# A change to a kernel

A Trainium2 kernel in raw Bass for eight cores. Each change is traced through the code before it is run; then its result is given, and at the end why.

## The inputs

From the reference program:

~~~python
D_MODEL = 1024
BATCH = 1
SEQ = 1024
DEPTH = 1
HEAD_DIM = 64
N_Q_HEADS = 8
N_KV_HEADS = 2
GROUP = N_Q_HEADS // N_KV_HEADS
WINDOW = 128
BLOCK = 128
ATTN_WIDTH = N_Q_HEADS * HEAD_DIM
KV_WIDTH = N_KV_HEADS * HEAD_DIM
CONV_WIDTH_CH = 512
CONV_TAPS = 3
MIX_WIDTH = ATTN_WIDTH + CONV_WIDTH_CH
IN_WIDTH = ATTN_WIDTH + 2 * KV_WIDTH + 3 * CONV_WIDTH_CH
D_FF = 2816
EPS = 1e-6
NEG_INF = -1e30
kernel_name = "hybrid_swa_sink_shortconv_convffn"
_drawn_inputs = setup_inputs
def setup_inputs(seed: int = 0) -> dict:
    key = jax.random.key(seed)
    ks = jax.random.split(key, 16)
    f = jnp.float32
    L = DEPTH
    def gain(k, n):
        return jnp.ones((L, n), f) + 0.05 * jax.random.normal(k, (L, n), f)
    return {
        "x": jax.random.normal(ks[0], (BATCH, SEQ, D_MODEL), f),
        "attn_norm_w": gain(ks[1], D_MODEL),
        "w_in": jax.random.normal(ks[2], (L, D_MODEL, IN_WIDTH), f) * D_MODEL ** -0.5,
        "q_norm_w": gain(ks[3], HEAD_DIM),
        "k_norm_w": gain(ks[4], HEAD_DIM),
        "sinks": 0.5 * jax.random.normal(ks[5], (L, N_Q_HEADS), f),
        "conv_mix_w": jax.random.normal(ks[6], (L, CONV_TAPS, CONV_WIDTH_CH), f) * CONV_TAPS ** -0.5,
        "attn_out_norm_w": gain(ks[7], ATTN_WIDTH),
        "conv_out_norm_w": gain(ks[8], CONV_WIDTH_CH),
        "w_out": jax.random.normal(ks[9], (L, MIX_WIDTH, D_MODEL), f) * MIX_WIDTH ** -0.5,
        "ffn_norm_w": gain(ks[10], D_MODEL),
        "w_up": jax.random.normal(ks[11], (L, D_MODEL, 2 * D_FF), f) * D_MODEL ** -0.5,
        "ffn_conv_w": jax.random.normal(ks[12], (L, CONV_TAPS, 2 * D_FF), f) * CONV_TAPS ** -0.5,
        "w_down": jax.random.normal(ks[13], (L, D_FF, D_MODEL), f) * D_FF ** -0.5,
    }
def setup_inputs(seed=0):
    import zlib
    import numpy as np
    out = dict(_drawn_inputs(seed))
    spreads = {}
    factors = {'sinks': 8.0}
    for name, (base, spread) in spreads.items():
        noise = np.random.default_rng([zlib.crc32(name.encode()), seed]).standard_normal(out[name].shape)
        drawn = base * np.exp(spread * noise) if base else spread * noise
        out[name] = __import__('jax').numpy.asarray(drawn.astype(out[name].dtype))
    for name, factor in factors.items():
        out[name] = (out[name] * factor).astype(out[name].dtype)
    return out
~~~

## The kernel

This version passes the check below. Parts that the changes do not touch are left out, as marked.

~~~python
import numpy as np
import concourse.bass as bass
from concourse import mybir
from contextlib import ExitStack
P = 128
CORES = 8
F32 = mybir.dt.float32
F32R = mybir.dt.float32r
ALU = mybir.AluOpType
ACT = mybir.ActivationFunctionType
D = 1024
SEQ = 1024
OWN = SEQ // CORES
HD = 64
NQ = 8
NKV = 2
GROUP = NQ // NKV
WINDOW = 128
CONV = 512
FF = 2816
TAPS = 3
EPS = 1e-6
NEG = -1e30
KT = D // P
NC = CONV // P
NF = FF // P
LOOK = TAPS - 1
FW = OWN + LOOK
CW = OWN + 2 * LOOK
BACK = LOOK + WINDOW - 1
KW = OWN + BACK
F0 = KW - FW
C0 = KW - CW
G_X = 0
G_F = G_X + KT
G_Q = G_F + KT
G_K = G_Q + 1
G_A = G_K + 1
G_C = G_A + GROUP
T_MIX = G_C + NC
T_FF = T_MIX + NC * TAPS
SINK = T_FF + 2 * NF * TAPS
SINK_H = SINK + NQ
NCOEF = SINK_H + NKV
IDENT = 0
MASK = IDENT + P
MASK_H = MASK + 2 * P
NCONST = MASK_H + BACK
TILE_K, TILE_V, TILE_Q, TILE_C = 0, 1, 2, 2 + GROUP
N_IN = TILE_C + 3 * NC
N_OUT = KT
TILE_OUT = N_IN
TILE_UP = TILE_OUT + N_OUT
CHUNK = 2 * KT * P
SLOTS = 8
OUT_PARTS = [slice(0, 512), slice(512, 768), slice(768, D)]
LAG = 2
RING = LAG + 2
def chunk_order():
    order = [("tiles", t) for t in range(0, TILE_UP, 2)]
    for i in range(NF // 2):
        order += [("tiles", TILE_UP + 4 * i), ("tiles", TILE_UP + 4 * i + 2), ("down", 2 * i)]
    return order
ORDER = chunk_order()
CHUNK_OF = {key: n for n, key in enumerate(ORDER)}
def build(nc):
    x_in_d = nc.dram_tensor("x_cols", (P, KT, KW), F32, kind="ExternalInput").ap()
    coef_d = nc.dram_tensor("coef", (P, NCOEF), F32, kind="ExternalInput").ap()
    const_d = nc.dram_tensor("const", (P, NCONST), F32, kind="ExternalInput").ap()
    w_d = nc.dram_tensor("weights", (len(ORDER), P, CHUNK), F32, kind="ExternalInput").ap()
    out_d = nc.dram_tensor("out_rows", (OWN, D), F32, kind="ExternalOutput").ap()
    with ExitStack() as ctx:
        def sem(name):
            return ctx.enter_context(nc.semaphore(name))
        def sbuf(name, shape, dt=F32):
            return ctx.enter_context(nc.sbuf_tensor(name, shape, dt))
        ring = [sbuf(f"ring{i}", [P, CHUNK]) for i in range(SLOTS)]
        coef = sbuf("coef_sb", [P, NCOEF])
        const = sbuf("const_sb", [P, NCONST])
        ones = sbuf("ones", [P, P])
        head_ones = sbuf("head_ones", [P, P])
        eps = sbuf("eps", [P, 1])
        q_gain = sbuf("q_gain", [P, 1])
        xT = sbuf("xT", [P, KT, KW])
        xg = sbuf("xg", [P, KT, KW])
        xsq = sbuf("xsq", [P, KT, KW])
        x_sum = sbuf("x_sum", [P, KW])
        ln_x = sbuf("ln_x", [P, KW])
        r_x = sbuf("r_x", [P, KW])
        r_xx = sbuf("r_xx", [P, KW])
        k_raw = sbuf("k_raw", [P, KW])
        k_sq = sbuf("k_sq", [P, KW])
        vT = sbuf("vT", [P, KW])
        v_tok = sbuf("v_tok", [P, 3, P])
        q_raw = sbuf("q_raw", [P, GROUP, FW])
        q_sq = sbuf("q_sq", [P, GROUP, FW])
        ln_k = sbuf("ln_k", [P, KW])
        r_k = sbuf("r_k", [P, KW])
        ln_q = sbuf("ln_q", [P, GROUP, FW])
        r_q = sbuf("r_q", [P, GROUP, FW])
        kn = sbuf("kn", [P, KW])
        qn = sbuf("qn", [P, GROUP, FW])
        qn_h = sbuf("qn_h", [P, LOOK * GROUP])
        prob = sbuf("prob", [P, NQ, 2 * P])
        probT = sbuf("probT", [P, 4, GROUP * P])
        mx = sbuf("mx", [P, NQ])
        top = sbuf("top", [P, NQ])
        negm = sbuf("negm", [P, NQ])
# ... lines 109 to 113 left out
        HR = LOOK * GROUP
# ... lines 115 to 138 left out
        x1 = sbuf("x1", [P, KT, FW])
        x1g = sbuf("x1g", [P, KT, FW])
# ... lines 141 to 143 left out
        r_f = sbuf("r_f", [P, FW])
        z = sbuf("z", [P, 2, FW])
        acc_g = sbuf("acc_g", [P, 2, OWN])
        acc_u = sbuf("acc_u", [P, 2, OWN])
        silu_g = sbuf("silu_g", [P, 2, OWN])
        gated = sbuf("gated", [P, 2, OWN])
        act_hi = sbuf("act_hi", [P, RING, OWN], F32R)
        act_lo = sbuf("act_lo", [P, RING, OWN], F32R)
        wd_hi = sbuf("wd_hi", [P, RING, D], F32R)
        wd_lo = sbuf("wd_lo", [P, RING, D], F32R)
        out_sb = prob[:, :, :].rearrange("p h s -> p (h s)")[:, 0:D]
        ident = const[:, IDENT:IDENT + P]
        bank = [ctx.enter_context(nc.psum_tensor(f"bank{i}", [P, 512], F32)) for i in range(8)]
        PROJ = bank[0:3]
        SC = bank[3:7]
        MISC = bank[7]
        PV = [SC[0], SC[2]]
        OUT_BANK = [3, 4, 7, 0, 1, 2, 3, 4]
        UP = bank[0:5]
        SUM_F = bank[5]
        DOWN = bank[6:8]
        TURNED_UP = 4
        TURNED = [UP[(2 * NF - 1 - TURNED_UP) % len(UP)], SUM_F]
        slot_in = [sem(f"slot_in{i}") for i in range(SLOTS)]
        k_tile_in = [sem(f"k_tile_in{i}") for i in range(2)]
        x_in = [sem(f"x_in{i}") for i in range(KT // 2)]
# ... lines 170 to 182 left out
        tile_done = sem("tile_done")
# ... lines 184 to 214 left out
        mix_conv_out = sem("mix_conv_out")
        x1_out = sem("x1_out")
        x1_gained = sem("x1_gained")
        x1_squared = sem("x1_squared")
        x1_added = sem("x1_added")
        x1_summed = sem("x1_summed")
        x1_ln = sem("x1_ln")
        x1_rms = sem("x1_rms")
        z_out = sem("z_out")
        ff_chain = sem("ff_chain")
        silu_out = sem("silu_out")
        gated_out = sem("gated_out")
        act_hi_out = sem("act_hi_out")
        act_lo_out = sem("act_lo_out")
        wd_hi_out = sem("wd_hi_out")
        wd_lo_out = sem("wd_lo_out")
        down_done = sem("down_done")
        out_done = sem("out_done")
        x1_turned = sem("x1_turned")
        residual_out = sem("residual_out")
        out_copied = [sem(f"out_copied{n}") for n in range(len(OUT_PARTS))]
        def col(c):
            return coef[:, c:c + 1]
        def loaded(key):
            n = CHUNK_OF[key]
            return ring[n % SLOTS], slot_in[n % SLOTS], 16 * (n // SLOTS + 1)
        def conv_tile(j, part):
            return TILE_C + 3 * j + part
        block = ctx.enter_context(nc.Block())
        @block.sync
        def _(sp):
            quarter = CHUNK // 4
            for i in range(2):
                sp.dma_start(xT[:, 4 * i:4 * i + 2, :], x_in_d[:, 4 * i:4 * i + 2, :]).then_inc(x_in[2 * i], 16)
                part = slice(i * quarter, (i + 1) * quarter)
                sp.dma_start(ring[0][:, part], w_d[0][:, part]).then_inc(k_tile_in[i], 16)
            sp.dma_start(ring[0][:, 2 * quarter:CHUNK], w_d[0][:, 2 * quarter:CHUNK]).then_inc(slot_in[0], 16)
            sp.dma_start(const[:, :], const_d).then_inc(const_in, 16)
            for n in range(1, len(ORDER)):
                if n >= SLOTS:
                    kind, first = ORDER[n - SLOTS]
                    if kind == "tiles":
                        sp.wait_ge(tile_done, first + 2)
                    else:
                        sp.wait_ge(wd_hi_out, first + 2)
                        sp.wait_ge(wd_lo_out, first + 2)
                sp.dma_start(ring[n % SLOTS][:, :], w_d[n]).then_inc(slot_in[n % SLOTS], 16)
            for n in (1, 2):
                sp.wait_ge(out_copied[n], 1)
                sp.dma_start(out_d[:, OUT_PARTS[n]], out_sb[:, OUT_PARTS[n]]).then_inc(out_stored, 16)
            sp.wait_ge(out_stored, 16 * len(OUT_PARTS))
        @block.gpsimd
        def _(pool):
            pool.memset(eps[:, :], EPS)
            pool.memset(head_ones[:, :], 0.0).then_inc(set_up, 1)
            pool.wait_ge(set_up, 1)
            for h in range(2):
                pool.memset(head_ones[HD * h:HD * (h + 1), HD * h:HD * (h + 1)], 1.0).then_inc(set_up, 1)
            def add_attn_squares(g):
                pool.wait_ge(attn_squared, g + 1)
                pool.tensor_tensor(a_pair[:, g, :], a_sq[:, 2 * g, :], a_sq[:, 2 * g + 1, :], ALU.add).then_inc(attn_added, 1)
            for j in range(1, NC):
                if j == NC - 2:
                    for g in range(2):
                        add_attn_squares(g)
                pool.wait_ge(y_squared, j + 1)
                if j >= 2:
                    pool.wait_ge(y_added, j - 1)
                before = y_sq[:, 0, :] if j == 1 else y_sum[:, :]
                pool.tensor_tensor(y_sum[:, :], before, y_sq[:, j, :], ALU.add).then_inc(y_added, 1)
            for m in range(KT):
                pool.wait_ge(x1_out, m + 1)
                pool.tensor_tensor(x1_sq[:, m, :], x1[:, m, :], x1[:, m, :], ALU.mult).then_inc(x1_squared, 1)
                if m == 0:
                    continue
                pool.wait_ge(x1_squared, m + 1)
                if m >= 2:
                    pool.wait_ge(x1_added, m - 1)
                before = x1_sq[:, 0, :] if m == 1 else x1_sum[:, :]
                pool.tensor_tensor(x1_sum[:, :], before, x1_sq[:, m, :], ALU.add).then_inc(x1_added, 1)
            for f in range(NF):
                src, _, _ = loaded(("down", f - f % 2))
                pool.wait_ge(wd_hi_out, f + 1)
                pool.tensor_tensor(wd_lo[:, f % RING, :], src[:, (f % 2) * D:(f % 2 + 1) * D],
                                  wd_hi[:, f % RING, :].bitcast(F32), ALU.subtract).then_inc(wd_lo_out, 1)
        @block.scalar
        def _(act):
            act.dma_start(coef[:, :], coef_d).then_inc(coef_in, 16)
# ... lines 303 to 305 left out
            def rsqrt_ln(dst, total, width, done):
                act.activation(dst, total, ACT.Ln, bias=eps[:, 0:1], scale=1.0 / width).then_inc(done, 1)
            def rsqrt_exp(dst, ln, done):
                act.activation(dst, ln, ACT.Exp, scale=-0.5).then_inc(done, 1)
# ... lines 310 to 335 left out
            def probT_copy(f):
                act.wait_ge(prob_turned, f + 1)
                act.activation(probT[:, f, :], SC[f][:, :], ACT.Copy).then_inc(probT_out, 1)
# ... lines 339 to 358 left out
            def attn_copy(g):
                act.wait_ge(pv_done[g], 1)
                act.activation(aT[:, 2 * g:2 * g + 2, LOOK:FW], PV[g][:, 0:2 * P].rearrange("p (j t) -> p j t", t=OWN),
                               ACT.Copy).then_inc(attn_out, 1)
            def attn_square(g):
                act.wait_ge(attn_out, g + 2)
                act.activation(a_sq[:, 2 * g:2 * g + 2, :], aT[:, 2 * g:2 * g + 2, :], ACT.Square).then_inc(attn_squared, 1)
# ... lines 366 to 375 left out
            rsqrt_ln(ln_a[:, :], SC[1][:, 0:FW], NQ * HD, attn_ln)
            act.wait_ge(attn_ln, 1)
            rsqrt_exp(r_a[:, :], ln_a[:, :], attn_rms)
            act.wait_ge(conv_chain, 5 * NC)
            act.activation(y_sq[:, NC - 1, :], y[:, NC - 1, :], ACT.Square).then_inc(y_squared, 1)
            act.wait_ge(y_summed, 1)
            rsqrt_ln(ln_c[:, :], SC[3][:, 0:FW], CONV, y_ln)
            act.wait_ge(y_ln, 1)
            rsqrt_exp(r_c[:, :], ln_c[:, :], y_rms)
            for m in range(KT):
                act.wait_ge(x1_out, m + 1)
                act.activation(x1g[:, m, :], x1[:, m, :], ACT.Copy, scale=col(G_F + m)).then_inc(x1_gained, 1)
            act.wait_ge(x1_summed, 1)
            rsqrt_ln(ln_f[:, :], SUM_F[:, 0:FW], D, x1_ln)
            act.wait_ge(x1_ln, 1)
            rsqrt_exp(r_f[:, :], ln_f[:, :], x1_rms)
            def round_down(f):
                src, came, value = loaded(("down", f - f % 2))
                act.wait_ge(came, value)
                if f >= RING:
                    act.wait_ge(down_done, f - RING + 1)
                act.activation(wd_hi[:, f % RING, :], src[:, (f % 2) * D:(f % 2 + 1) * D],
                               ACT.Copy).then_inc(wd_hi_out, 1)
            round_down(0)
            for f in range(NF):
                if f < NF - 1:
                    round_down(f + 1)
                act.wait_ge(ff_chain, 6 * f + 3)
                if f >= 2:
                    act.wait_ge(gated_out, f - 1)
                act.activation(silu_g[:, f % 2, :], acc_g[:, f % 2, :], ACT.Silu).then_inc(silu_out, 1)
                act.wait_ge(gated_out, f + 1)
                act.activation(act_hi[:, f % RING, :], gated[:, f % 2, :], ACT.Copy).then_inc(act_hi_out, 1)
            for n in range(2):
                act.wait_ge(x1_turned, n + 1)
                act.activation(out_sb[:, n * 512:(n + 1) * 512], TURNED[n][:, :], ACT.Copy).then_inc(residual_out, 1)
            act.wait_ge(out_copied[0], 1)
            act.dma_start(out_d[:, OUT_PARTS[0]], out_sb[:, OUT_PARTS[0]]).then_inc(out_stored, 16)
        @block.tensor
        def _(pe):
            def product(out, key, t, rhs, first=0, last=KT, before=None):
                w, came, value = loaded(key)
                in_parts = key == ("tiles", 0) and t == 0
                if not in_parts:
                    pe.wait_ge(came, value)
                for k in range(first, last):
                    if in_parts and k % (KT // 2) == 0:
                        pe.wait_ge(k_tile_in[k // (KT // 2)], 16)
                    if before:
                        before(k)
                    mm = pe.matmul(out, w[:, (t * KT + k) * P:(t * KT + k + 1) * P], rhs(k),
                                   start=k == 0, stop=k == KT - 1)
                return mm
            def project(n, between=None):
                start = F0 if TILE_Q <= n < TILE_C or (n >= TILE_C and (n - TILE_C) % 3 == 2) else \
                    C0 if n >= TILE_C else 0
                if n >= 3:
                    pe.wait_ge(proj_read, n - 2)
                def before(k):
                    if n == 0:
                        pe.wait_ge(x_gained, k + 1)
                    if between:
                        between(k)
                product(PROJ[n % 3][:, 0:KW - start], ("tiles", n - n % 2), n % 2,
                        lambda k: xg[:, k, start:KW], before=before).then_inc(tile_done, 1)
            def turn(g):
                pe.wait_ge(divided, g + 1)
                for s in range(2):
                    for i in range(4):
                        mm = pe.transpose(SC[2 * g + s][:, i * P:(i + 1) * P],
                                          prob[:, 4 * g + i, s * P:(s + 1) * P], ident)
                    mm.then_inc(prob_turned, 1)
            def attend(g):
                pe.wait_ge(probT_out, 2 * g + 2)
                for s in range(2):
                    for kv in range(NKV):
                        rows = slice(HD * kv, HD * (kv + 1))
                        mm = pe.matmul(PV[g][rows, 0:2 * P], v_tok[:, 1 + s, rows],
                                       probT[:, 2 * g + s, 2 * kv * P:2 * (kv + 1) * P], start=s == 0, stop=s == 1)
                mm.then_inc(pv_done[g], 1)
# ... lines 456 to 459 left out
            def sum_squares(k):
                if k == 1:
                    pe.wait_ge(x_added, KT // 2)
                    pe.matmul(MISC[:, 0:KW], ones[:, :], x_sum[:, :], start=True, stop=True).then_inc(x_summed, 1)
# ... lines 464 to 493 left out
            def score_back(kv):
                rows = slice(HD * kv, HD * (kv + 1))
                pe.matmul(MISC[0:HR, kv * BACK:(kv + 1) * BACK], qn_h[rows, :], kn[rows, 0:BACK],
                          start=True, stop=True).then_inc(scores_done, 1)
            def score_other_back(k):
                if k == 2:
                    pe.wait_ge(scores_done, 3)
                    score_back(1)
# ... lines 502 to 532 left out
            def mixer(m, first, last):
                return product(bank[OUT_BANK[m]][:, 0:FW], ("tiles", TILE_OUT + m - m % 2), m % 2,
                               lambda k: mix[:, k, :], first, last)
            AHEAD = 6
# ... lines 537 to 547 left out
            for m in range(AHEAD, KT):
                pe.wait_ge(x1_out, m - AHEAD + 1)
                mixer(m, 0, KT).then_inc(tile_done, 1)
            def up(n):
                if n >= len(UP):
                    pe.wait_ge(z_out, n - len(UP) + 1)
                def gained(k):
                    if n == 0:
                        pe.wait_ge(x1_gained, k + 1 if k < KT - 1 else KT)
                if n == 0:
                    pe.wait_ge(x1_out, AHEAD)
                product(UP[n % len(UP)][:, 0:FW], ("tiles", TILE_UP + n - n % 2), n % 2, lambda k: x1g[:, k, :],
                        before=gained).then_inc(tile_done, 1)
            def down(f, halves=(0, 1)):
                pe.wait_ge(act_lo_out, f + 1)
                pe.wait_ge(wd_lo_out, f + 1)
                r = f % RING
                for n in halves:
                    cols = slice(n * 512, (n + 1) * 512)
                    for i, (a, w) in enumerate(((act_hi, wd_hi), (act_hi, wd_lo), (act_lo, wd_hi))):
                        mm = pe.matmul(DOWN[n][:, :], a[:, r, :], w[:, r, cols], start=f == 0 and i == 0,
                                       stop=f == NF - 1 and i == 2)
                    if f == NF - 1:
                        mm.then_inc(out_done, 1)
                    elif n == 1:
                        mm.then_inc(down_done, 1)
            def turn_mixed():
                for n in range(2):
                    if n == 0:
                        pe.wait_ge(z_out, 2 * NF - TURNED_UP)
                    for i in range(KT // 2):
                        mm = pe.transpose(TURNED[n][:, i * P:(i + 1) * P], x1[:, KT // 2 * n + i, LOOK:FW], ident)
                    mm.then_inc(x1_turned, 1)
            for f in range(NF):
                up(2 * f)
                if f == 0:
                    pe.wait_ge(x1_added, KT - 1)
                    pe.matmul(SUM_F[:, 0:FW], ones[:, :], x1_sum[:, :], start=True, stop=True).then_inc(x1_summed, 1)
                up(2 * f + 1)
                if f >= LAG:
                    down(f - LAG)
            turn_mixed()
            for n in range(2):
                for f in range(NF - LAG, NF):
                    down(f, (n,))
        @block.vector
        def _(dve):
            dve.memset(ones[:, :], 1.0).then_inc(ones_set, 1)
            dve.wait_ge(coef_in, 16)
            def add_x_squares(i):
                dve.wait_ge(x_squared, i + 1)
                if i >= 2:
                    dve.wait_ge(x_added, i - 1)
                dve.tensor_tensor(xsq[:, 0:2, :], xsq[:, 0:2, :], xsq[:, 2 * i:2 * i + 2, :], ALU.add).then_inc(x_added, 1)
# ... lines 602 to 613 left out
            def take(n, dst, factor):
                dve.wait_ge(tile_done, n + 1)
                src = PROJ[n % 3][:, 0:factor.free_size()]
                dve.tensor_tensor(dst, src, factor, ALU.mult).then_inc(proj_read, 1)
            def take_c(j):
                if j == 0:
                    dve.wait_ge(rxx_out, 1)
                take(conv_tile(j, 0), c_sb[:, j % 2, :], r_xx[:, C0:KW])
            def take_u(j):
                dve.wait_ge(proj_read, conv_tile(j, 0) + 1)
                take(conv_tile(j, 1), cu[:, j % 2, :], c_sb[:, j % 2, :])
            def convolve(j):
                taps = [col(T_MIX + TAPS * j + i) for i in range(TAPS)]
                acc, src = cacc[:, j % 2, :], cu[:, j % 2, :]
                dve.wait_ge(proj_read, conv_tile(j, 1) + 1)
                dve.tensor_scalar(acc, src[:, 2:2 + FW], taps[2], None, ALU.mult).then_inc(conv_chain, 1)
                for i in (1, 0):
                    dve.wait_ge(conv_chain, 5 * j + 2 - i)
                    dve.scalar_tensor_tensor(acc, src[:, i:i + FW], taps[i], acc, ALU.mult, ALU.add).then_inc(conv_chain, 1)
                dve.wait_ge(conv_chain, 5 * j + 3)
                dve.tensor_tensor(acc, acc, r_x[:, F0:KW], ALU.mult).then_inc(conv_chain, 1)
            def take_b(j):
                n = conv_tile(j, 2)
                dve.wait_ge(tile_done, n + 1)
                dve.wait_ge(conv_chain, 5 * j + 4)
                dve.tensor_tensor(y[:, j, :], PROJ[n % 3][:, 0:FW], cacc[:, j % 2, :], ALU.mult).then_inc(conv_chain, 1)
                dve.wait_ge(conv_chain, 5 * j + 5)
                dve.sem_inc(proj_read, 1)
            def shifts(n, m_, t_, nm_, s_, sink):
                dve.wait_ge(masked, n + 1)
                dve.tensor_tensor(t_, m_, sink, ALU.max).then_inc(shift, 1)
                dve.wait_ge(shift, 3 * n + 1)
                dve.tensor_scalar(nm_, t_, -1.0, None, ALU.mult).then_inc(shift, 1)
                dve.tensor_tensor(s_, sink, t_, ALU.subtract).then_inc(shift, 1)
            def mask_max(g):
                dve.wait_ge(scores_done, g + 1)
                for h in range(GROUP * g, GROUP * (g + 1)):
                    mm = dve.tensor_tensor_reduce(out=prob[:, h, :], in0=SC[h // 2][:, (h % 2) * 2 * P:(h % 2 + 1) * 2 * P],
                                                  in1=const[:, MASK:MASK + 2 * P], scale=1.0, scalar=-3e38,
                                                  op0=ALU.add, op1=ALU.max, accum_out=mx[:, h:h + 1])
                mm.then_inc(masked, 1)
                cols = slice(GROUP * g, GROUP * (g + 1))
                shifts(g, mx[:, cols], top[:, cols], negm[:, cols], sd[:, cols],
                       coef[:, SINK + GROUP * g:SINK + GROUP * (g + 1)])
            def mask_max_h():
                dve.wait_ge(scores_done, 4)
                for g in range(NKV):
                    mm = dve.tensor_tensor_reduce(out=prob_h[:, g, :], in0=MISC[0:HR, g * BACK:(g + 1) * BACK],
                                                  in1=const[0:HR, MASK_H:MASK_H + BACK], scale=1.0, scalar=-3e38,
                                                  op0=ALU.add, op1=ALU.max, accum_out=mx_h[:, g:g + 1])
                mm.then_inc(masked, 1)
                shifts(2, mx_h[:, :], top_h[:, :], negm_h[:, :], sd_h[:, :], coef[0:HR, SINK_H:SINK_H + NKV])
            def reciprocals(n, d_, e_, s_, r_):
                dve.wait_ge(exps, n + 1)
                dve.tensor_tensor(s_, d_, e_, ALU.add).then_inc(denom, 1)
                dve.wait_ge(denom, 2 * n + 1)
                dve.reciprocal(r_, s_).then_inc(denom, 1)
                dve.wait_ge(denom, 2 * n + 2)
            def divide(g):
                cols = slice(GROUP * g, GROUP * (g + 1))
                reciprocals(g, den[:, cols], es[:, cols], dsum[:, cols], rden[:, cols])
                for h in range(GROUP * g, GROUP * (g + 1)):
                    mm = dve.tensor_scalar(prob[:, h, :], prob[:, h, :], rden[:, h:h + 1], None, ALU.mult)
                mm.then_inc(divided, 1)
            def divide_h():
                reciprocals(2, den_h[:, :], es_h[:, :], dsum_h[:, :], rden_h[:, :])
                for g in range(NKV):
                    mm = dve.tensor_scalar(prob_h[:, g, :], prob_h[:, g, :], rden_h[:, g:g + 1], None, ALU.mult)
                mm.then_inc(divided, 1)
# ... lines 683 to 721 left out
            for i in range(NC):
                dve.scalar_tensor_tensor(mix[:, GROUP + i, :], y[:, i, :], col(G_C + i), r_c[:, :],
                                         ALU.mult, ALU.mult).then_inc(mix_conv_out, 1)
            for m in range(KT):
                dve.wait_ge(tile_done, TILE_OUT + m + 1)
                dve.tensor_tensor(x1[:, m, :], bank[OUT_BANK[m]][:, 0:FW], xT[:, m, F0:KW], ALU.add).then_inc(x1_out, 1)
            def ff_convolve(n):
                f, s = n // 2, n % 2
                zt, acc = z[:, s, :], (acc_g, acc_u)[s][:, f % 2, :]
                taps = [col(T_FF + TAPS * (f + s * NF) + i) for i in range(TAPS)]
                dve.wait_ge(tile_done, TILE_UP + n + 1)
                dve.tensor_tensor(zt, UP[n % len(UP)][:, 0:FW], r_f[:, :], ALU.mult).then_inc(z_out, 1)
                dve.wait_ge(z_out, n + 1)
                dve.tensor_scalar(acc, zt[:, 2:2 + OWN], taps[2], None, ALU.mult).then_inc(ff_chain, 1)
                for i in (1, 0):
                    dve.wait_ge(ff_chain, 3 * n + 2 - i)
                    dve.scalar_tensor_tensor(acc, zt[:, i:i + OWN], taps[i], acc, ALU.mult, ALU.add).then_inc(ff_chain, 1)
            dve.wait_ge(x1_rms, 1)
            for f in range(NF):
                ff_convolve(2 * f)
                ff_convolve(2 * f + 1)
                dve.wait_ge(silu_out, f + 1)
                dve.wait_ge(ff_chain, 6 * f + 6)
                dve.tensor_tensor(gated[:, f % 2, :], silu_g[:, f % 2, :], acc_u[:, f % 2, :], ALU.mult).then_inc(gated_out, 1)
                dve.wait_ge(act_hi_out, f + 1)
                dve.tensor_tensor(act_lo[:, f % RING, :], gated[:, f % 2, :], act_hi[:, f % RING, :].bitcast(F32),
                                  ALU.subtract).then_inc(act_lo_out, 1)
            dve.wait_ge(residual_out, 2)
            for n, part in enumerate(OUT_PARTS):
                half = part.start // 512
                dve.wait_ge(out_done, half + 1)
                dve.tensor_tensor(out_sb[:, part], DOWN[half][:, part.start - 512 * half:part.stop - 512 * half],
                                  out_sb[:, part], ALU.add).then_inc(out_copied[n], 1)
# ... lines 755 to 758 left out
    cols = [list(range(attn, attn + width)), list(range(attn + width, attn + 2 * width))]
# ... lines 760 to 762 left out
        for part in (1, 2, 0):
            first = base + part * CONV + j * P
            cols.append(list(range(first, first + P)))
    tiles = [w_in[:, c] for c in cols]
# ... lines 767 to 772 left out
    for n, (kind, first) in enumerate(ORDER):
        if kind == "tiles":
# ... lines 775 to 792 left out
def coefficients(attn_norm_w, ffn_norm_w, q_norm_w, k_norm_w, attn_out_norm_w, conv_out_norm_w,
# ... lines 794 to 797 left out
    table[:, G_Q] = np.tile(q_norm_w, 2)
    table[:, G_K] = np.tile(k_norm_w, 2)
# ... lines 800 to 803 left out
    order = [GROUP * kv + 2 * g + i for g in range(2) for kv in range(NKV) for i in range(2)]
# ... lines 805 to 820 left out
        cols = np.ascontiguousarray(rows.T.reshape(KT, P, KW).transpose(1, 0, 2))
# ... lines 822 to 827 left out
~~~

## The check

Each version is built for the chip and then run in the instruction-level simulator with its race detector on. The run must end, and the outputs must be finite and agree with the reference within bounds. A version can fail by a data race, a semaphore race, a deadlock, NaN or inf, wrong values, a read of memory that it has not written, or a refusal by the build. The simulator fills memory that was never written with NaN and refuses most reads of bytes that still belong to an earlier tile.

## Change 1, to the kernel above

~~~diff
--- before.py
+++ after.py
@@ -56,13 +56,34 @@
 OUT_PARTS = [slice(0, 512), slice(512, 768), slice(768, D)]
 LAG = 2
 RING = LAG + 2
+RAW_TILES = 6
+PART = KT * P
+PARTS = 7
+SHARED_FROM = 2
 def chunk_order():
     order = [("tiles", t) for t in range(0, TILE_UP, 2)]
-    for i in range(NF // 2):
-        order += [("tiles", TILE_UP + 4 * i), ("tiles", TILE_UP + 4 * i + 2), ("down", 2 * i)]
-    return order
+    order += [("tiles", TILE_UP), ("tiles", TILE_UP + 2)]
+    for i in range(NF // 2 - 1):
+        order += [("tiles", TILE_UP + 4 * i + 4), ("down", 2 * i), ("tiles", TILE_UP + 4 * i + 6)]
+    return order + [("down", NF - 2)]
 ORDER = chunk_order()
 CHUNK_OF = {key: n for n, key in enumerate(ORDER)}
+def split_blocks():
+    blocks = []
+    for f in range(NF):
+        blocks += [("up", 2 * f), ("up", 2 * f + 1)]
+        if f >= LAG:
+            blocks.append(("down", f - LAG))
+    return blocks + [("down", f) for f in range(NF - LAG, NF)]
+BLOCKS = split_blocks()
+BLOCK_OF = {key: b for b, key in enumerate(BLOCKS)}
+def rest_engine(b):
+    kind, i = BLOCKS[b]
+    if b < 7:
+        return "pool" if b in (0, 2) else "dve"
+    return "dve" if kind == "down" or i % 8 == 7 else "pool"
+def rests_by(engine, b):
+    return sum(rest_engine(c) == engine for c in range(b + 1))
 def build(nc):
     x_in_d = nc.dram_tensor("x_cols", (P, KT, KW), F32, kind="ExternalInput").ap()
     coef_d = nc.dram_tensor("coef", (P, NCOEF), F32, kind="ExternalInput").ap()
@@ -75,6 +96,8 @@
         def sbuf(name, shape, dt=F32):
             return ctx.enter_context(nc.sbuf_tensor(name, shape, dt))
         ring = [sbuf(f"ring{i}", [P, CHUNK]) for i in range(SLOTS)]
+        part_hi = [sbuf(f"part_hi{i}", [P, PART], F32R) for i in range(SHARED_FROM)]
+        part_lo = [sbuf(f"part_lo{i}", [P, PART], F32R) for i in range(SHARED_FROM)]
         coef = sbuf("coef_sb", [P, NCOEF])
         const = sbuf("const_sb", [P, NCONST])
         ones = sbuf("ones", [P, P])
@@ -82,27 +105,12 @@
         eps = sbuf("eps", [P, 1])
         q_gain = sbuf("q_gain", [P, 1])
         xT = sbuf("xT", [P, KT, KW])
-        xg = sbuf("xg", [P, KT, KW])
-        xsq = sbuf("xsq", [P, KT, KW])
         x_sum = sbuf("x_sum", [P, KW])
         ln_x = sbuf("ln_x", [P, KW])
         r_x = sbuf("r_x", [P, KW])
         r_xx = sbuf("r_xx", [P, KW])
-        k_raw = sbuf("k_raw", [P, KW])
-        k_sq = sbuf("k_sq", [P, KW])
-        vT = sbuf("vT", [P, KW])
-        v_tok = sbuf("v_tok", [P, 3, P])
-        q_raw = sbuf("q_raw", [P, GROUP, FW])
-        q_sq = sbuf("q_sq", [P, GROUP, FW])
-        ln_k = sbuf("ln_k", [P, KW])
-        r_k = sbuf("r_k", [P, KW])
-        ln_q = sbuf("ln_q", [P, GROUP, FW])
-        r_q = sbuf("r_q", [P, GROUP, FW])
-        kn = sbuf("kn", [P, KW])
-        qn = sbuf("qn", [P, GROUP, FW])
         qn_h = sbuf("qn_h", [P, LOOK * GROUP])
         prob = sbuf("prob", [P, NQ, 2 * P])
-        probT = sbuf("probT", [P, 4, GROUP * P])
         mx = sbuf("mx", [P, NQ])
         top = sbuf("top", [P, NQ])
         negm = sbuf("negm", [P, NQ])
@@ -149,8 +157,31 @@
         gated = sbuf("gated", [P, 2, OWN])
         act_hi = sbuf("act_hi", [P, RING, OWN], F32R)
         act_lo = sbuf("act_lo", [P, RING, OWN], F32R)
-        wd_hi = sbuf("wd_hi", [P, RING, D], F32R)
-        wd_lo = sbuf("wd_lo", [P, RING, D], F32R)
+        xg_hi = sbuf("xg_hi", [P, KT, FW], F32R)
+        xg_lo = sbuf("xg_lo", [P, KT, FW], F32R)
+        h_hi = sbuf("h_hi", [P, KT, FW], F32R)
+        h_lo = sbuf("h_lo", [P, KT, FW], F32R)
+        with ExitStack() as early:
+            def early_sbuf(name, shape):
+                return early.enter_context(nc.sbuf_tensor(name, shape, F32))
+            xg = early_sbuf("xg", [P, KT, KW])
+            xsq = early_sbuf("xsq", [P, KT, KW])
+            k_raw = early_sbuf("k_raw", [P, KW])
+            k_sq = early_sbuf("k_sq", [P, KW])
+            vT = early_sbuf("vT", [P, KW])
+            v_tok = early_sbuf("v_tok", [P, 3, P])
+            q_raw = early_sbuf("q_raw", [P, GROUP, FW])
+            q_sq = early_sbuf("q_sq", [P, GROUP, FW])
+            ln_k = early_sbuf("ln_k", [P, KW])
+            r_k = early_sbuf("r_k", [P, KW])
+            ln_q = early_sbuf("ln_q", [P, GROUP, FW])
+            r_q = early_sbuf("r_q", [P, GROUP, FW])
+            kn = early_sbuf("kn", [P, KW])
+            qn = early_sbuf("qn", [P, GROUP, FW])
+            probT = early_sbuf("probT", [P, 4, GROUP * P])
+        for i in range(SHARED_FROM, PARTS):
+            part_hi.append(sbuf(f"part_hi{i}", [P, PART], F32R))
+            part_lo.append(sbuf(f"part_lo{i}", [P, PART], F32R))
         out_sb = prob[:, :, :].rearrange("p h s -> p (h s)")[:, 0:D]
         ident = const[:, IDENT:IDENT + P]
         bank = [ctx.enter_context(nc.psum_tensor(f"bank{i}", [P, 512], F32)) for i in range(8)]
@@ -162,8 +193,8 @@
         UP = bank[0:5]
         SUM_F = bank[5]
         DOWN = bank[6:8]
-        TURNED_UP = 4
-        TURNED = [UP[(2 * NF - 1 - TURNED_UP) % len(UP)], SUM_F]
+        TURNED = SUM_F
+        TURN_AT = (4, 8)
         slot_in = [sem(f"slot_in{i}") for i in range(SLOTS)]
         k_tile_in = [sem(f"k_tile_in{i}") for i in range(2)]
         x_in = [sem(f"x_in{i}") for i in range(KT // 2)]
@@ -215,6 +246,16 @@
         mix_conv_out = sem("mix_conv_out")
         x1_out = sem("x1_out")
         x1_gained = sem("x1_gained")
+        xg_hi_out = sem("xg_hi_out")
+        xg_lo_out = sem("xg_lo_out")
+        h_out = sem("h_out")
+        h_hi_out = sem("h_hi_out")
+        h_lo_out = sem("h_lo_out")
+        tap_out = sem("tap_out")
+        up_read = sem("up_read")
+        part_hi_out = sem("part_hi_out")
+        rest_by_pool = sem("rest_by_pool")
+        rest_by_dve = sem("rest_by_dve")
         x1_squared = sem("x1_squared")
         x1_added = sem("x1_added")
         x1_summed = sem("x1_summed")
@@ -226,8 +267,6 @@
         gated_out = sem("gated_out")
         act_hi_out = sem("act_hi_out")
         act_lo_out = sem("act_lo_out")
-        wd_hi_out = sem("wd_hi_out")
-        wd_lo_out = sem("wd_lo_out")
         down_done = sem("down_done")
         out_done = sem("out_done")
         x1_turned = sem("x1_turned")
@@ -240,6 +279,24 @@
             return ring[n % SLOTS], slot_in[n % SLOTS], 16 * (n // SLOTS + 1)
         def conv_tile(j, part):
             return TILE_C + 3 * j + part
+        def raw_block(b):
+            kind, i = BLOCKS[b]
+            key = ("tiles", TILE_UP + i - i % 2) if kind == "up" else ("down", i - i % 2)
+            src, came, value = loaded(key)
+            return src[:, (i % 2) * PART:(i % 2 + 1) * PART], came, value
+        def rest_done(b):
+            engine = rest_engine(b)
+            return (rest_by_pool if engine == "pool" else rest_by_dve), rests_by(engine, b)
+        def block_used(b):
+            kind, i = BLOCKS[b]
+            return (tile_done, TILE_UP + i + 1) if kind == "up" else (down_done, i + 1)
+        def chain_count(n):
+            return 5 * ((n + 1) // 2) + 2 * ((n + 1) % 2)
+        def subtract_rest(engine, b, done):
+            src, _, _ = raw_block(b)
+            engine.wait_ge(part_hi_out, b + 1)
+            engine.tensor_tensor(part_lo[b % PARTS][:, :], src, part_hi[b % PARTS][:, :].bitcast(F32),
+                                 ALU.subtract).then_inc(done, 1)
         block = ctx.enter_context(nc.Block())
         @block.sync
         def _(sp):
@@ -253,11 +310,12 @@
             for n in range(1, len(ORDER)):
                 if n >= SLOTS:
                     kind, first = ORDER[n - SLOTS]
-                    if kind == "tiles":
+                    if kind == "tiles" and first < TILE_UP:
                         sp.wait_ge(tile_done, first + 2)
                     else:
-                        sp.wait_ge(wd_hi_out, first + 2)
-                        sp.wait_ge(wd_lo_out, first + 2)
+                        for i in range(2):
+                            b = BLOCK_OF[("up", first - TILE_UP + i) if kind == "tiles" else ("down", first + i)]
+                            sp.wait_ge(*rest_done(b))
                 sp.dma_start(ring[n % SLOTS][:, :], w_d[n]).then_inc(slot_in[n % SLOTS], 16)
             for n in (1, 2):
                 sp.wait_ge(out_copied[n], 1)
@@ -277,6 +335,8 @@
                 if j == NC - 2:
                     for g in range(2):
                         add_attn_squares(g)
+                if j == NC - 1:
+                    subtract_rest(pool, 0, rest_by_pool)
                 pool.wait_ge(y_squared, j + 1)
                 if j >= 2:
                     pool.wait_ge(y_added, j - 1)
@@ -292,11 +352,16 @@
                     pool.wait_ge(x1_added, m - 1)
                 before = x1_sq[:, 0, :] if m == 1 else x1_sum[:, :]
                 pool.tensor_tensor(x1_sum[:, :], before, x1_sq[:, m, :], ALU.add).then_inc(x1_added, 1)
-            for f in range(NF):
-                src, _, _ = loaded(("down", f - f % 2))
-                pool.wait_ge(wd_hi_out, f + 1)
-                pool.tensor_tensor(wd_lo[:, f % RING, :], src[:, (f % 2) * D:(f % 2 + 1) * D],
-                                  wd_hi[:, f % RING, :].bitcast(F32), ALU.subtract).then_inc(wd_lo_out, 1)
+            subtract_rest(pool, 2, rest_by_pool)
+            pool.wait_ge(xg_lo_out, KT)
+            pool.wait_ge(x1_rms, 1)
+            for i in range(2):
+                half = slice(i * KT // 2, (i + 1) * KT // 2)
+                pool.tensor_tensor(x1g[:, half, :], x1g[:, half, :],
+                                   r_f[:, :].unsqueeze(1).broadcast_to((P, KT // 2, FW)), ALU.mult).then_inc(h_out, 1)
+            for b in range(7, len(BLOCKS)):
+                if rest_engine(b) == "pool":
+                    subtract_rest(pool, b, rest_by_pool)
         @block.scalar
         def _(act):
             act.dma_start(coef[:, :], coef_d).then_inc(coef_in, 16)
@@ -376,39 +441,79 @@
             rsqrt_ln(ln_a[:, :], SC[1][:, 0:FW], NQ * HD, attn_ln)
             act.wait_ge(attn_ln, 1)
             rsqrt_exp(r_a[:, :], ln_a[:, :], attn_rms)
+            def round_block(b):
+                src, came, value = raw_block(b)
+                act.wait_ge(came, value)
+                if b == SHARED_FROM:
+                    act.wait_ge(tile_done, N_IN)
+                if b >= PARTS:
+                    act.wait_ge(*block_used(b - PARTS))
+                act.activation(part_hi[b % PARTS][:, :], src, ACT.Copy).then_inc(part_hi_out, 1)
+            round_block(0)
             act.wait_ge(conv_chain, 5 * NC)
             act.activation(y_sq[:, NC - 1, :], y[:, NC - 1, :], ACT.Square).then_inc(y_squared, 1)
             act.wait_ge(y_summed, 1)
             rsqrt_ln(ln_c[:, :], SC[3][:, 0:FW], CONV, y_ln)
             act.wait_ge(y_ln, 1)
             rsqrt_exp(r_c[:, :], ln_c[:, :], y_rms)
+            round_block(1)
+            round_block(2)
+            def round_gained(m):
+                act.wait_ge(x1_gained, m + 1)
+                act.activation(xg_hi[:, m, :], x1g[:, m, :], ACT.Copy).then_inc(xg_hi_out, 1)
             for m in range(KT):
                 act.wait_ge(x1_out, m + 1)
                 act.activation(x1g[:, m, :], x1[:, m, :], ACT.Copy, scale=col(G_F + m)).then_inc(x1_gained, 1)
+                if m >= 1:
+                    round_gained(m - 1)
+                if m == 4:
+                    round_block(3)
+            round_gained(KT - 1)
             act.wait_ge(x1_summed, 1)
             rsqrt_ln(ln_f[:, :], SUM_F[:, 0:FW], D, x1_ln)
             act.wait_ge(x1_ln, 1)
             rsqrt_exp(r_f[:, :], ln_f[:, :], x1_rms)
-            def round_down(f):
-                src, came, value = loaded(("down", f - f % 2))
-                act.wait_ge(came, value)
+            def first_tap(f):
+                n = 2 * f
+                tap = col(T_FF + TAPS * f + LOOK)
+                if n < RAW_TILES:
+                    act.wait_ge(z_out, n + 1)
+                    src = z[:, n % 2, LOOK:FW]
+                else:
+                    act.wait_ge(tile_done, TILE_UP + n + 1)
+                    src = UP[n % len(UP)][:, LOOK:FW]
+                act.activation(acc_g[:, f % 2, :], src, ACT.Copy, scale=tap).then_inc(tap_out, 1)
+            def round_gated(f):
+                act.wait_ge(gated_out, f + 1)
                 if f >= RING:
                     act.wait_ge(down_done, f - RING + 1)
-                act.activation(wd_hi[:, f % RING, :], src[:, (f % 2) * D:(f % 2 + 1) * D],
-                               ACT.Copy).then_inc(wd_hi_out, 1)
-            round_down(0)
+                act.activation(act_hi[:, f % RING, :], gated[:, f % 2, :], ACT.Copy).then_inc(act_hi_out, 1)
+            round_block(4)
             for f in range(NF):
-                if f < NF - 1:
-                    round_down(f + 1)
-                act.wait_ge(ff_chain, 6 * f + 3)
+                if f == 0:
+                    for i in range(2):
+                        half = slice(i * KT // 2, (i + 1) * KT // 2)
+                        act.wait_ge(h_out, i + 1)
+                        act.activation(h_hi[:, half, :], x1g[:, half, :], ACT.Copy).then_inc(h_hi_out, 1)
+                ahead = [BLOCK_OF[("up", 2 * f + 4 + i)] for i in range(2) if f + 2 < NF]
+                ahead += [BLOCK_OF[("down", f)]]
+                first_tap(f)
+                if f >= 1:
+                    round_gated(f - 1)
+                if len(ahead) == 3:
+                    for b in ahead[:2]:
+                        if b > 4:
+                            round_block(b)
+                act.wait_ge(ff_chain, chain_count(2 * f))
                 if f >= 2:
                     act.wait_ge(gated_out, f - 1)
                 act.activation(silu_g[:, f % 2, :], acc_g[:, f % 2, :], ACT.Silu).then_inc(silu_out, 1)
-                act.wait_ge(gated_out, f + 1)
-                act.activation(act_hi[:, f % RING, :], gated[:, f % 2, :], ACT.Copy).then_inc(act_hi_out, 1)
-            for n in range(2):
-                act.wait_ge(x1_turned, n + 1)
-                act.activation(out_sb[:, n * 512:(n + 1) * 512], TURNED[n][:, :], ACT.Copy).then_inc(residual_out, 1)
+                round_block(ahead[-1])
+                if f in TURN_AT:
+                    n = TURN_AT.index(f)
+                    act.wait_ge(x1_turned, n + 1)
+                    act.activation(out_sb[:, n * 512:(n + 1) * 512], TURNED[:, :], ACT.Copy).then_inc(residual_out, 1)
+            round_gated(NF - 1)
             act.wait_ge(out_copied[0], 1)
             act.dma_start(out_d[:, OUT_PARTS[0]], out_sb[:, OUT_PARTS[0]]).then_inc(out_stored, 16)
         @block.tensor
@@ -549,44 +654,60 @@
                 pe.wait_ge(x1_out, m - AHEAD + 1)
                 mixer(m, 0, KT).then_inc(tile_done, 1)
             def up(n):
+                b = BLOCK_OF[("up", n)]
+                hi, lo = part_hi[b % PARTS], part_lo[b % PARTS]
+                a_hi, a_lo = (xg_hi, xg_lo) if n < RAW_TILES else (h_hi, h_lo)
+                out = UP[n % len(UP)][:, 0:FW]
                 if n >= len(UP):
-                    pe.wait_ge(z_out, n - len(UP) + 1)
-                def gained(k):
-                    if n == 0:
-                        pe.wait_ge(x1_gained, k + 1 if k < KT - 1 else KT)
+                    pe.wait_ge(up_read, n - len(UP) + 1)
                 if n == 0:
                     pe.wait_ge(x1_out, AHEAD)
-                product(UP[n % len(UP)][:, 0:FW], ("tiles", TILE_UP + n - n % 2), n % 2, lambda k: x1g[:, k, :],
-                        before=gained).then_inc(tile_done, 1)
+                if n == RAW_TILES:
+                    pe.wait_ge(h_lo_out, 2)
+                pe.wait_ge(part_hi_out, b + 1)
+                for k in range(KT):
+                    if n == 0:
+                        pe.wait_ge(xg_lo_out, k + 1)
+                    w = hi[:, k * P:(k + 1) * P]
+                    pe.matmul(out, w, a_hi[:, k, :], start=k == 0, stop=False)
+                    pe.matmul(out, w, a_lo[:, k, :], start=False, stop=False)
+                pe.wait_ge(*rest_done(b))
+                for k in range(KT):
+                    mm = pe.matmul(out, lo[:, k * P:(k + 1) * P], a_hi[:, k, :], start=False, stop=k == KT - 1)
+                mm.then_inc(tile_done, 1)
             def down(f, halves=(0, 1)):
+                b = BLOCK_OF[("down", f)]
+                w_hi, w_lo = part_hi[b % PARTS], part_lo[b % PARTS]
                 pe.wait_ge(act_lo_out, f + 1)
-                pe.wait_ge(wd_lo_out, f + 1)
+                pe.wait_ge(*rest_done(b))
                 r = f % RING
                 for n in halves:
                     cols = slice(n * 512, (n + 1) * 512)
-                    for i, (a, w) in enumerate(((act_hi, wd_hi), (act_hi, wd_lo), (act_lo, wd_hi))):
-                        mm = pe.matmul(DOWN[n][:, :], a[:, r, :], w[:, r, cols], start=f == 0 and i == 0,
+                    for i, (a, w) in enumerate(((act_hi, w_hi), (act_hi, w_lo), (act_lo, w_hi))):
+                        mm = pe.matmul(DOWN[n][:, :], a[:, r, :], w[:, cols], start=f == 0 and i == 0,
                                        stop=f == NF - 1 and i == 2)
                     if f == NF - 1:
                         mm.then_inc(out_done, 1)
                     elif n == 1:
                         mm.then_inc(down_done, 1)
-            def turn_mixed():
-                for n in range(2):
-                    if n == 0:
-                        pe.wait_ge(z_out, 2 * NF - TURNED_UP)
-                    for i in range(KT // 2):
-                        mm = pe.transpose(TURNED[n][:, i * P:(i + 1) * P], x1[:, KT // 2 * n + i, LOOK:FW], ident)
-                    mm.then_inc(x1_turned, 1)
+            def turn_mixed(n):
+                if n == 0:
+                    pe.wait_ge(x1_ln, 1)
+                else:
+                    pe.wait_ge(residual_out, n)
+                for i in range(KT // 2):
+                    mm = pe.transpose(TURNED[:, i * P:(i + 1) * P], x1[:, KT // 2 * n + i, LOOK:FW], ident)
+                mm.then_inc(x1_turned, 1)
             for f in range(NF):
                 up(2 * f)
                 if f == 0:
                     pe.wait_ge(x1_added, KT - 1)
                     pe.matmul(SUM_F[:, 0:FW], ones[:, :], x1_sum[:, :], start=True, stop=True).then_inc(x1_summed, 1)
                 up(2 * f + 1)
+                if f in TURN_AT:
+                    turn_mixed(TURN_AT.index(f))
                 if f >= LAG:
                     down(f - LAG)
-            turn_mixed()
             for n in range(2):
                 for f in range(NF - LAG, NF):
                     down(f, (n,))
@@ -722,30 +843,68 @@
             for i in range(NC):
                 dve.scalar_tensor_tensor(mix[:, GROUP + i, :], y[:, i, :], col(G_C + i), r_c[:, :],
                                          ALU.mult, ALU.mult).then_inc(mix_conv_out, 1)
+            subtract_rest(dve, 1, rest_by_dve)
+            def gained_rest(m):
+                dve.wait_ge(xg_hi_out, m + 1)
+                dve.tensor_tensor(xg_lo[:, m, :], x1g[:, m, :], xg_hi[:, m, :].bitcast(F32), ALU.subtract).then_inc(xg_lo_out, 1)
             for m in range(KT):
                 dve.wait_ge(tile_done, TILE_OUT + m + 1)
                 dve.tensor_tensor(x1[:, m, :], bank[OUT_BANK[m]][:, 0:FW], xT[:, m, F0:KW], ALU.add).then_inc(x1_out, 1)
+                if m >= 2:
+                    gained_rest(m - 2)
+            for m in (KT - 2, KT - 1):
+                gained_rest(m)
+            subtract_rest(dve, 3, rest_by_dve)
             def ff_convolve(n):
-                f, s = n // 2, n % 2
-                zt, acc = z[:, s, :], (acc_g, acc_u)[s][:, f % 2, :]
-                taps = [col(T_FF + TAPS * (f + s * NF) + i) for i in range(TAPS)]
+                f, part = n // 2, n % 2
+                acc = (acc_g, acc_u)[part][:, f % 2, :]
+                taps = [col(T_FF + TAPS * (f + part * NF) + i) for i in range(TAPS)]
+                src = UP[n % len(UP)]
                 dve.wait_ge(tile_done, TILE_UP + n + 1)
-                dve.tensor_tensor(zt, UP[n % len(UP)][:, 0:FW], r_f[:, :], ALU.mult).then_inc(z_out, 1)
-                dve.wait_ge(z_out, n + 1)
-                dve.tensor_scalar(acc, zt[:, 2:2 + OWN], taps[2], None, ALU.mult).then_inc(ff_chain, 1)
-                for i in (1, 0):
-                    dve.wait_ge(ff_chain, 3 * n + 2 - i)
-                    dve.scalar_tensor_tensor(acc, zt[:, i:i + OWN], taps[i], acc, ALU.mult, ALU.add).then_inc(ff_chain, 1)
+                if n < RAW_TILES:
+                    src = z[:, n % 2, :]
+                    if n >= 2:
+                        dve.wait_ge(ff_chain, chain_count(n - 2))
+                    dve.tensor_tensor(src, UP[n % len(UP)][:, 0:FW], r_f[:, :], ALU.mult).then_inc(z_out, 1)
+                    dve.wait_ge(z_out, n + 1)
+                done = chain_count(n - 1) if n else 0
+                if part == 0:
+                    dve.wait_ge(tap_out, f + 1)
+                else:
+                    dve.tensor_scalar(acc, src[:, LOOK:FW], taps[2], None, ALU.mult).then_inc(ff_chain, 1)
+                    done += 1
+                    dve.wait_ge(ff_chain, done)
+                dve.scalar_tensor_tensor(acc, src[:, 1:1 + OWN], taps[1], acc, ALU.mult, ALU.add).then_inc(ff_chain, 1)
+                dve.wait_ge(ff_chain, done + 1)
+                last = dve.scalar_tensor_tensor(acc, src[:, 0:OWN], taps[0], acc, ALU.mult, ALU.add)
+                last.then_inc(ff_chain, 1)
+            def free_bank(n):
+                dve.wait_ge(ff_chain, chain_count(n))
+                dve.sem_inc(up_read, 1)
+            def gated_rest(f):
+                dve.wait_ge(act_hi_out, f + 1)
+                dve.tensor_tensor(act_lo[:, f % RING, :], gated[:, f % 2, :], act_hi[:, f % RING, :].bitcast(F32),
+                                  ALU.subtract).then_inc(act_lo_out, 1)
             dve.wait_ge(x1_rms, 1)
             for f in range(NF):
                 ff_convolve(2 * f)
+                if f == 0:
+                    for i in range(2):
+                        half = slice(i * KT // 2, (i + 1) * KT // 2)
+                        dve.wait_ge(h_hi_out, i + 1)
+                        dve.tensor_tensor(h_lo[:, half, :], x1g[:, half, :], h_hi[:, half, :].bitcast(F32),
+                                          ALU.subtract).then_inc(h_lo_out, 1)
+                if f >= 1:
+                    gated_rest(f - 1)
+                ahead = [BLOCK_OF[("up", 2 * f + 4 + i)] for i in range(2) if f + 2 < NF] + [BLOCK_OF[("down", f)]]
+                for b in ahead:
+                    if b > 3 and rest_engine(b) == "dve":
+                        subtract_rest(dve, b, rest_by_dve)
                 ff_convolve(2 * f + 1)
                 dve.wait_ge(silu_out, f + 1)
-                dve.wait_ge(ff_chain, 6 * f + 6)
+                dve.wait_ge(ff_chain, chain_count(2 * f + 1))
                 dve.tensor_tensor(gated[:, f % 2, :], silu_g[:, f % 2, :], acc_u[:, f % 2, :], ALU.mult).then_inc(gated_out, 1)
-                dve.wait_ge(act_hi_out, f + 1)
-                dve.tensor_tensor(act_lo[:, f % RING, :], gated[:, f % 2, :], act_hi[:, f % RING, :].bitcast(F32),
-                                  ALU.subtract).then_inc(act_lo_out, 1)
+            gated_rest(NF - 1)
             dve.wait_ge(residual_out, 2)
             for n, part in enumerate(OUT_PARTS):
                 half = part.start // 512
~~~

### Trace

1. Hunks in order.
 - Constants: adds `RAW_TILES`, `PART`, `PARTS`, `SHARED_FROM`; reorders `ORDER`; adds `BLOCKS`, `rest_engine` and `rests_by`.
 - SBUF: adds `part_hi/lo` (7 each) and `xg_hi/lo`, `h_hi/lo`. Removes `wd_hi/lo`. Moves `xg` through `probT` into an `early` stack whose bytes parts 2 to 6 reuse.
 - PSUM: `TURNED` becomes `SUM_F` alone, used at f = 4 and 8.
 - Semaphores: adds `up_read`, `tap_out`, `part_hi_out`, `rest_by_pool`, `rest_by_dve`, `xg_*_out`, `h_*` and others. Drops `wd_*_out`.
 - Helpers `raw_block`, `rest_done`, `block_used`, `chain_count`, `subtract_rest`.
 - sync: refill waits for up and down chunks become `rest_done`.
 - Pool: rests of blocks 0, 2 and later ones; scaling of `x1g` by `r_f` in place.
 - ACT: `round_block`, `round_gained`, `first_tap`, `round_gated`, copies of turned tiles.
 - PE: `up` with three products, `down` from parts, `turn_mixed(n)`.
 - DVE: rests, `gained_rest`, new `ff_convolve`, `free_bank`, `gated_rest`.

2. Block numbering. f=0 gives b0, b1; f=1 gives b2, b3; f=2 gives up4=b4, up5=b5, down0=b6. For 2 ≤ f ≤ 21, up(2f)=3f-2, up(2f+1)=3f-1 and down(f-2)=3f, so down19=63; then down20=64 and down21=65, 66 in all. ACT rounds 0, 1, 2, 3, 4, then at f=0 5 and 6, at f=1 7, 8, 9, at f=19 61, 62, 63, at f=20 64 and at f=21 65. The order is ascending, so `part_hi_out >= b+1` names block b.

3. Do the rest counts follow each engine's order? Pool does 0, 2, then 7, 10, 11 and on. DVE does 1, 3, 4, 5, 6, then 8 (i=7, so `i % 8 == 7`) and 9. `rests_by` counts the same ascending sets, and each semaphore has one incrementing engine.

4. Space. `KW`=257, `FW`=130. Early buffers: 2·8224 + 6·1028 + 1536 + 5·2080 + 8192 = 42,744 bytes. The reused parts take 10·4096 = 40,960 bytes, so they fit in that stretch. Permanent change: +16,384 (parts 0, 1) + 16,640 (four split buffers) - 32,768 (`wd`), which is +256 bytes. Growth is negligible.

5. Can parts 2 to 6 overwrite live early data? `round_block(2)` has `act.wait_ge(tile_done, N_IN)` with N_IN=18, so the last projection has read `xg`. On ACT it also follows `act.wait_ge(y_summed, 1)`, and the attention norm `r_a` before it consumed the attended values, whose PE reads of `probT` and `v_tok` came earlier through `pv_done`. The lo parts follow `part_hi_out`. No unordered access shows in the printed lines.

6. Ring refills. Chunks 0 to 12 are old tiles, 13 and 14 are up 0 to 3, 15 is up 4/5, 16 is down 0/1. Chunk 21 replaces 13 and waits on rests of b0 and b1; each rest itself waited on the rounding, so both readers are finished.

7. First trips of the FFN. ACT at f=0 waits `h_out`; Pool supplies it after `xg_lo_out >= 8` and `x1_rms`. DVE writes `z` for n=0 without needing `h_hi`, then waits `tap_out >= 1`, which ACT gives after rounding `h_hi`. The in-place write of `x1g` follows all `gained_rest` reads through `xg_lo_out`. `chain_count` gives 2, 5, 7, 10, matching two increments for a gate tile and three for an up tile. These waits are all satisfiable.

8. `z` reuse: n=2 waits `chain_count(0)`=2, whose increments lie behind `tap_out`, so ACT's read of slot 0 is finished too.

9. UP bank release. Previously PE waited on `z_out`, incremented by every `ff_convolve`. Now `up(n)` has:
 `if n >= len(UP): pe.wait_ge(up_read, n - len(UP) + 1)`.
 With `len(UP)`=5, up(0) to up(4) take banks 0 to 4 without this wait, and up(5) requires `up_read >= 1`. Who increments it? The only increment is `dve.sem_inc(up_read, 1)` in `free_bank(n)`.

10. Is `free_bank` called? The DVE FFN loop is printed in full: `ff_convolve(2 * f)`, the `h_lo` pair at f=0, `gated_rest(f - 1)`, the `subtract_rest` calls, `ff_convolve(2 * f + 1)`, waits on `silu_out` and `ff_chain`, then the `gated` product. `ff_convolve` increments `z_out` and `ff_chain` only; `last.then_inc(ff_chain, 1)` does not touch `up_read`. `gated_rest(NF - 1)` and the output adds follow. No line calls `free_bank`. Could a left-out line do so? The semaphore and the function are new in this diff, while left-out lines are unchanged ones that precede them, so none can name them. `up_read` stays 0.

11. Following the stop. PE completes up(0) to up(3), then up(4), and stops at up(5) in f=2 on `up_read >= 1`. `tile_done` stays at 26+5=31. ACT at f=2 rounds b10 and b11 (waiting b3 and b4, both used), then reaches b12, whose `block_used(5)` needs `tile_done >= 32`. DVE at f=2 needs `part_hi_out >= 13` for b12 and stops. Even without that, nothing would raise `up_read`. sync never sees `out_copied` and cannot finish.

12. Remaining places, briefly. `turn_mixed(0)` waits `x1_ln`, so `SUM_F` has been read; `turn_mixed(1)` waits `residual_out >= 1`. Both lie at f=4 and 8, past the stop. The PSUM reads of `UP` by `first_tap` and DVE are chained through `tap_out`, and PE writes another bank. The `r_f` broadcast on Pool stays in SBUF, so the operand is legal for that engine.

13. Weighing. The missing increment of `up_read` stops PE on every schedule at up(5). No race, bad value or space fault was found before that point. The forecast is a deadlock, with PE waiting on a semaphore that nothing raises.

Verdict before the run: it deadlocks (chance of passing: 2 in 100).

### Result

The version deadlocked.

~~~text
DeadlockException: Deadlock detected!
simulate(): machine quiescent with 21 timeline(s) still parked — deadlock:
  core 0 I-110: parked on SemWait { wait: SyncWait { sync_type: semaphore, id: 173, ant_name: Some("rest_by_dve"), wait_mode: sem_ge_imm, wait_value: Some(8), wait_reg: None }, receive_overhead_ns: 0 }
  core 0 I-1303: parked on SemWait { wait: SyncWait { sync_type: semaphore, id: 170, ant_name: Some("up_read"), wait_mode: sem_ge_imm, wait_value: Some(1), wait_reg: None }, receive_overhead_ns: 12 }
  core 0 I-241: parked on SemWait { wait: SyncWait { sync_type: semaphore, id: 171, ant_name: Some("part_hi_out"), wait_mode: sem_ge_imm, wait_value: Some(14), wait_reg: None }, receive_overhead_ns: 35 }
[cut]
~~~

## Trying a fix

Steps 9 to 11 found it: the message's `up_read >= 1` is PE's wait at up(5), and `free_bank` is never called. `part_hi_out >= 14` (Pool, block 13) and `rest_by_dve >= 8` (sync, block 12) follow from that stop. The message is cut.

~~~diff
--- before.py
+++ after.py
@@ -889,4 +889,5 @@
             for f in range(NF):
                 ff_convolve(2 * f)
+                free_bank(2 * f)
                 if f == 0:
                     for i in range(2):
@@ -902,4 +903,5 @@
                         subtract_rest(dve, b, rest_by_dve)
                 ff_convolve(2 * f + 1)
+                free_bank(2 * f + 1)
                 dve.wait_ge(silu_out, f + 1)
                 dve.wait_ge(ff_chain, chain_count(2 * f + 1))
~~~

Each tile now raises `up_read` once, after `chain_count(n)`. ACT's bank read lies behind `tap_out`, so PE overwrites only a finished bank. The new waits count DVE's own earlier increments and close no cycle: up(2f+1) needs only `free_bank(2f-4)`, two trips back. The total is 44, of which PE needs 39. The remaining risk is a fault in the later trips, or in reused bytes under left-out lines, that the stop hid. Chance of passing: 88 in 100.

The patched version passed the check.

The run confirms that the calls of `free_bank` remove the stop and that no later trip hides a second fault in the simulator; the patched version was not run on a chip. It cures the fault with the change's own helper and takes back no hunk. For n < `RAW_TILES` it orders a little more than needed: only the multiply into `z` reads the bank, yet the release waits for the taps. The pass does not prove any hunk alone.

## Why change 1 failed

The deciding rule, from the code, is that a wait needs an increment that is executed: a helper that is defined but not called raises nothing. Before the change, `up(n)` waited on `z_out`, which the multiply that reads the bank raised in every `ff_convolve`. A chip would hang too: the debugging page of the Trainium skill lists an unsatisfiable semaphore wait as a cause of hangs.

The trace in hindsight. Steps 9 and 10 decided it, and step 11 recounts the stop of PE, ACT and DVE correctly. It did not name the stops of Pool at block 13 and of sync at block 12, mentioning for sync only the later `out_copied`. Step 5 rested partly on left-out attention lines. The patched version keeps the shared bytes, the refill waits and the turned tiles at f = 4 and 8, so its pass settles those doubts for the simulator only.

To carry over. When a change makes a wait use a new semaphore whose increment sits in a helper function, look for a call of that helper in the loop, and count the first trip that needs it.
